# A change to a kernel

A Trainium2 kernel in raw Bass for eight cores. Each change is traced through the code before it is run; then its result is given, and at the end why.

## The inputs

From the reference program:

~~~python
D_MODEL = 2048
BATCH = 4
SEQ = 4096
DEPTH = 1
MEM_LEN = 256
POOL_WIDTH = D_MODEL // 2
POOL_WINDOWS = (2, 4, 8, 16)
POOL_GROUPS = len(POOL_WINDOWS)
POOL_GROUP_DIM = POOL_WIDTH // POOL_GROUPS
SGU_WIDTH = D_MODEL // 2
SGU_CHUNK = 128
SGU_HEADS = 8
SGU_HEAD_DIM = SGU_WIDTH // SGU_HEADS
XATTN_HEADS = 4
XATTN_HEAD_DIM = D_MODEL // 8
XATTN_WIDTH = XATTN_HEADS * XATTN_HEAD_DIM
BRANCH_WIDTHS = (POOL_WIDTH, SGU_WIDTH, XATTN_WIDTH)
MIX_WIDTH = POOL_WIDTH + SGU_WIDTH + XATTN_WIDTH
IN_SPLITS = (POOL_WIDTH, POOL_WIDTH, SGU_WIDTH, SGU_WIDTH, SGU_WIDTH, XATTN_WIDTH, XATTN_WIDTH)
IN_WIDTH = sum(IN_SPLITS)
EPS = 1e-6
kernel_name = "hybrid_pool_sgu_memxattn_layer"
def setup_inputs(seed: int = 0) -> dict:
    key = jax.random.key(seed)
    ks = jax.random.split(key, 16)
    f32 = jnp.float32
    nrm = lambda k, shape, s: jax.random.normal(k, shape, f32) * s
    return {
        "x": nrm(ks[0], (BATCH, SEQ, D_MODEL), 1.0),
        "mem": nrm(ks[1], (BATCH, MEM_LEN, D_MODEL), 1.0),
        "norm_pre": 1.0 + nrm(ks[2], (DEPTH, D_MODEL), 0.05),
        "w_in": nrm(ks[3], (DEPTH, D_MODEL, IN_WIDTH), D_MODEL ** -0.5),
        "pool_w": nrm(ks[4], (DEPTH, POOL_GROUPS, POOL_GROUP_DIM, POOL_GROUP_DIM), POOL_GROUP_DIM ** -0.5),
        "pool_scale": 1.0 + nrm(ks[5], (DEPTH, POOL_WIDTH), 0.1),
        "sgu_ln_g": 1.0 + nrm(ks[6], (DEPTH, SGU_WIDTH), 0.05),
        "sgu_ln_b": nrm(ks[7], (DEPTH, SGU_WIDTH), 0.02),
        "sgu_w": nrm(ks[8], (DEPTH, SGU_HEADS, SGU_CHUNK, SGU_CHUNK), SGU_CHUNK ** -0.5),
        "sgu_b": 1.0 + nrm(ks[9], (DEPTH, SGU_HEADS, SGU_CHUNK), 0.1),
        "mem_norm": 1.0 + nrm(ks[10], (D_MODEL,), 0.05),
        "w_kv": nrm(ks[11], (DEPTH, D_MODEL, 2 * XATTN_WIDTH), D_MODEL ** -0.5),
        "branch_norm": 1.0 + nrm(ks[12], (DEPTH, MIX_WIDTH), 0.05),
        "w_out": nrm(ks[13], (DEPTH, MIX_WIDTH, D_MODEL), MIX_WIDTH ** -0.5),
        "norm_post": 1.0 + nrm(ks[14], (DEPTH, D_MODEL), 0.05),
    }
~~~

## The kernel

This version passes the check below. Parts that the changes do not touch are left out, as marked.

~~~python
import numpy as np
import ml_dtypes
from contextlib import ExitStack
import concourse.bass as bass
import concourse.mybir as mybir
from concourse.bass_utils import run_bass_kernel_spmd
F32 = mybir.dt.float32
BF16 = mybir.dt.bfloat16
AF = mybir.ActivationFunctionType
ALU = mybir.AluOpType
AX = mybir.AxisListType
class Buf:
    __slots__ = ("name", "wtok", "rtoks")
    def __init__(self, name):
        self.name = name
        self.wtok = None
        self.rtoks = {}
class Prog:
# ... lines 19 to 23 left out
    def _newtok(self, sem, inc):
        self.count[sem] = self.count.get(sem, 0) + inc
        return (sem, self.count[sem])
    def op(self, eng, fn, reads=(), writes=(), waits=(), dma_sem=None, signal=True, first_waits_only=False):
        w = {}
        def add(t):
            if t is None:
                return
            s, v = t
            if w.get(s, 0) < v:
                w[s] = v
        for t in waits:
            add(t)
        for b in reads:
            add(b.wtok)
        for b in writes:
            add(b.wtok)
            for s, v in b.rtoks.items():
                add((s, v))
        tok = None
        if dma_sem is not None:
            tok = self._newtok(dma_sem, 16)
            self.is_dma_sem.add(dma_sem)
        elif signal:
            tok = self._newtok("e_" + eng, 1)
        self.lists[eng].append((fn, sorted(w.items()), tok))
        if tok is not None:
            for b in reads:
                if b.rtoks.get(tok[0], 0) < tok[1]:
                    b.rtoks[tok[0]] = tok[1]
            for b in writes:
                b.wtok = tok
                b.rtoks = {}
        return tok
    def group(self, eng, fns, reads=(), writes=(), waits=()):
        n = len(fns)
        if n == 1:
            return self.op(eng, fns[0], reads, writes, waits=waits)
        w = {}
        def add(t):
            if t is None:
                return
            s, v = t
            if w.get(s, 0) < v:
                w[s] = v
        for t in waits:
            add(t)
        for b in reads:
            add(b.wtok)
        for b in writes:
            add(b.wtok)
            for s, v in b.rtoks.items():
                add((s, v))
        self.lists[eng].append((fns[0], sorted(w.items()), None))
        for f in fns[1:-1]:
            self.lists[eng].append((f, [], None))
        tok = self._newtok("e_" + eng, 1)
        self.lists[eng].append((fns[-1], [], tok))
        for b in reads:
            if b.rtoks.get(tok[0], 0) < tok[1]:
                b.rtoks[tok[0]] = tok[1]
        for b in writes:
            b.wtok = tok
            b.rtoks = {}
        return tok
# ... lines 89 to 92 left out
    def emit(self, nc, block, sems):
        engmap = {"pe": block.tensor, "act": block.scalar, "dve": block.vector,
                  "pool": block.gpsimd, "sp": block.sync}
        for e in self.ENG:
            lst = self.lists[e]
            own = "e_" + e
            def body(eng, lst=lst, own=own, e=e):
                seen = {}
                for fn, waits, tok in lst:
                    for s, v in waits:
# ... lines 103 to 108 left out
                    if fn is None:
                        continue
                    ins = fn(eng)
                    if tok is not None:
                        ins.then_inc(sems[tok[0]], 16 if tok[0] in self.is_dma_sem else 1)
            engmap[e](body)
D = 2048
TC = 2048
NTT = TC // 128
# ... lines 118 to 122 left out
PG_B = 8192
W_KEYS = []
# ... lines 125 to 130 left out
for _i in range(8):
    W_KEYS.append(("kv", _i))
for _d in range(4):
    for _b in range(3):
        W_KEYS.append(("wo", _d, _b))
W_INDEX = {k: i for i, k in enumerate(W_KEYS)}
def build_program():
    nc = bass.Bass("TRN2", target_bir_lowering=False)
    P = Prog()
# ... lines 140 to 154 stand in the diff
    y_d = nc.dram_tensor("y_scr", [12, 128, 4096], BF16, kind="Internal").ap()
    es = ExitStack()
    def sb(name, shape, dt):
        return es.enter_context(nc.sbuf_tensor(name, list(shape), dt))
# ... lines 159 to 176 stand in the diff
        return memf[:, off // 4:off // 4 + n]
    hist = [dict() for _ in range(NPG)]
    live = [[] for _ in range(NPG)]
    used = [False] * NPG
    free = []
    def take(*pages):
        for p in pages:
            assert not used[p], p
            used[p] = True
            if p in free:
                free.remove(p)
    def nbuf(name, *pages):
        b = Buf(name)
        for p in pages:
            assert used[p], (name, p)
            for s, v in hist[p].items():
                if b.rtoks.get(s, 0) < v:
                    b.rtoks[s] = v
            live[p].append(b)
        return b
    def drop(*pages, dyn=True):
        for p in pages:
            assert used[p], p
            for b in live[p]:
                toks = list(b.rtoks.items())
                if b.wtok is not None:
                    toks.append(b.wtok)
                for s, v in toks:
                    if hist[p].get(s, 0) < v:
                        hist[p][s] = v
            live[p] = []
            used[p] = False
            if dyn:
                free.append(p)
    def dyn():
        p = free.pop(0)
        assert not used[p]
        used[p] = True
        return p
    ST_SSX, ST_RSX, ST_VS, ST_VQ, ST_VM, ST_VR, ST_VT = 0, 20, 40, 56, 72, 88, 104
    ST_RBR, ST_MX, ST_NB, ST_RI, ST_RS, ST_SO, ST_FO, ST_FR = 120, 168, 176, 184, 192, 256, 320, 336
# ... lines 218 to 225 stand in the diff
    bank_free = [1, 2, 3, 4, 5, 6, 7]
    def balloc():
        return bank_free.pop(0)
    def bfree(*bs):
        for b in bs:
            assert b not in bank_free
            bank_free.append(b)
    def bpair():
        best = min((b for b in (1, 3, 5) if b in bank_free and b + 1 in bank_free),
                   key=lambda b: max(bank_free.index(b), bank_free.index(b + 1)))
# ... lines 236 to 240 left out
    def tr(out, in_):
        return lambda e: e.transpose(out, in_, ident[:])
    def psb(b, lo=0, hi=512):
        return ps[:, b, lo:hi]
    def psb_bf(b):
        return ps[:, b, :].bitcast(BF16)
    def dma_sp(out, in_, reads=(), writes=(), sem=None, waits=()):
        return P.op("sp", lambda e: e.dma_start(out=out, in_=in_), reads, writes, waits=waits, dma_sem=sem)
    def dma_pool(out, in_, reads=(), writes=(), sem=None, waits=()):
        return P.op("pool", lambda e: e.dma_start(out=out, in_=in_), reads, writes, waits=waits, dma_sem=sem)
    def page_bf(p):
        return vb(p * PG_B, 4096)
    def page_f(p):
        return vf(p * PG_B, 2048)
    HT = [(2 * tb, 2 * tb + 1) for tb in range(4)]
    VN = [12, 13, 14, 15]
    PB = 22
    PS0, PS1 = 23, 24
    take(*range(0, 8))
    take(*VN)
    take(PB, PS0, PS1)
    free.extend([8, 9, 10, 11, 16, 17, 18, 19, 20, 21])
    wpage = {}
    stream = [("v", 0, 0), ("v", 0, 1), ("v", 1, 0), ("v", 1, 1)]
    for j in range(4):
        stream += [("gb", j), ("u", j)]
    for g in range(4):
        stream += [("xa", g), ("ga", g)]
        if g == 0:
            stream += [("kv", 0)]
        if g == 1:
            stream += [("kv", 1), ("kv", 2), ("kv", 3)]
        if g == 2:
            stream += [("kv", 4), ("kv", 5), ("kv", 6), ("kv", 7)]
# ... lines 275 to 288 stand in the diff
        return page_bf(wpage[key][0]).rearrange("p (k c) -> p k c", k=16)
    def w8(key):
        return page_bf(wpage[key][0]).rearrange("p (k c) -> p k c", k=8)
    def wbuf(key):
        return wpage[key][1]
    def wdone(*keys):
        for k in keys:
            p, _ = wpage.pop(k)
            drop(p)
    hT_b = [[nbuf("hT%d_%d" % (tt, hf), HT[tt // 4][hf]) for hf in range(2)] for tt in range(NTT)]
    hTh_b = Buf("hTh")
    hTv = [[page_bf(HT[tb][hf]).rearrange("p (k t) -> p k t", k=8) for hf in range(2)] for tb in range(4)]
    def hT_k(tb, k):
        return hTv[tb][k // 8][:, k % 8, :]
    def hT_bufs(tb):
# ... lines 304 to 359 stand in the diff
    wsT_b, tsg_b, junk_b = nbuf("wsT", PB), nbuf("tsg", PB), nbuf("junk", PB)
    small_b = Buf("small")
# ... lines 362 to 399 stand in the diff
        bks = [bank[b], bank[b + 1]]
        stb = Buf("st_ln")
        P.op("act", lambda e: e.activation(out=junk, in_=pv, func=AF.Identity, scale=-1.0 / 1024,
                                           accum_out=sc(ST_VS + tt)), reads=bks, writes=[stb, junk_b])
        P.op("act", lambda e: e.activation(out=junk, in_=pv, func=AF.Square, scale=1.0 / 32,
                                           accum_out=sc(ST_VQ + tt)), reads=bks, writes=[stb, junk_b])
        P.op("dve", lambda e: e.tensor_tensor(out=sc(ST_VT + tt), in0=sc(ST_VS + tt), in1=sc(ST_VS + tt),
                                              op=ALU.mult), reads=[stb], writes=[stb])
# ... lines 408 to 453 stand in the diff
        wt["p"] = p
        wt["b"] = [nbuf("wtmp", p), nbuf("triu", p)]
        dma_sp(vf(p * PG_B, 1024), sgu_wt_d, writes=[wt["b"][0]], sem="d_m0")
        dma_sp(vf(p * PG_B + 4096, 128), triu_d, writes=[wt["b"][1]], sem="d_m1")
        dma_sp(tsg.rearrange("p h t -> p (h t)"), sgu_b_d.partition_broadcast(128), writes=[tsg_b], sem="d_c5")
    def sgu_mask():
        p = wt["p"]
        wtmp = vf(p * PG_B, 1024).rearrange("p (h t) -> p h t", h=8)
        triu = vf(p * PG_B + 4096, 128)
        P.op("dve", lambda e: e.tensor_tensor(out=wsT, in0=wtmp,
                                              in1=triu.rearrange("p (h t) -> p h t", h=1).to_broadcast([128, 8, 128]),
                                              op=ALU.mult), reads=wt["b"], writes=[wsT_b])
        drop(p)
    def sgu_bias(half, b):
        fns = [mm(psb(b, q * 128, (q + 1) * 128), ones_bf[:], wsT[:, half * 4 + q, :], True, True)
               for q in range(4)]
        P.group("pe", fns, reads=[wsT_b, stat_b], writes=[bank[b]])
        for q in range(4):
            h = half * 4 + q
# ... lines 473 to 523 stand in the diff
        if tt in (8, 9):
            sgu_bias(tt - 8, v_bank(tt + 3, 1))
    wdone(("v", 0, 0), ("v", 0, 1), ("v", 1, 0), ("v", 1, 1))
    drop(PS0, PS1, dyn=False)
    take(PS0, PS1)
    SG = PS0 * PG_B
    tmp_v = [vf(SG + i * 2048, 512) for i in range(3)]
    sil_v = [vf(SG + 6144 + i * 2048, 512) for i in range(3)]
    sq_v = [vb(SG + 12288 + i * 1024, 512) for i in range(3)]
    def stg_buf(name, off, nbytes):
        return nbuf(name, *range((SG + off) // PG_B, (SG + off + nbytes - 1) // PG_B + 1))
    tmp_b = [stg_buf("tmp%d" % i, i * 2048, 2048) for i in range(3)]
    sil_b = [stg_buf("sil%d" % i, 6144 + i * 2048, 2048) for i in range(3)]
    sq_b = [stg_buf("sq%d" % i, 12288 + i * 1024, 1024) for i in range(3)]
    ring_p = dyn()
    ring_b = [nbuf("yr%d" % i, ring_p) for i in range(8)]
    pump(keep=2, cap=6)
    ssb = bank[0]
    P.op("dve", lambda e: e.memset(ps[:, 0, 0:64], 0.0), writes=[ssb])
    rr = {"y": 0, "c": 0, "d": 0, "sm": 0, "rs": 0, "ring": 0}
    pend = []
    ystore = {}
    def flush_ss(keep=0):
        while len(pend) > keep:
            pend.pop(0)()
    def finish_y(br, ch, tb, pre_fn, pre_reads):
        flush_ss(keep=1)
# ... lines 551 to 555 left out
        tmp, sq = tmp_v[i], sq_v[i]
        yv = vb(ring_p * PG_B + r * 1024, 512)
# ... lines 558 to 560 left out
        tok = dma_sp(y_d[tb * 3 + br][:, ch * 512:(ch + 1) * 512], yv, reads=[ring_b[r]], sem="d_y%d" % r)
        ystore.setdefault((tb, br), []).append(tok)
        P.op("act", lambda e: e.activation(out=sq, in_=tmp, func=AF.Square), reads=[tmp_b[i]], writes=[sq_b[i]])
        def ss_group():
            fns = []
            for q in range(4):
                col = br * 16 + tb * 4 + q
# ... lines 568 to 579 left out
    def proj(key, col0, tb, b):
        W = w16(key)
        fns = [mm(psb(b), W[:, k, col0:col0 + 128], hT_k(tb, k), k == 0, k == 15) for k in range(16)]
# ... lines 583 to 588 left out
    def b_block(h, tb):
# ... lines 590 to 597 left out
        fns = [mm(psb(bz, q * 128, (q + 1) * 128), vn_v(tb * 4 + q)[:, h * 128:(h + 1) * 128], wsT[:, h, :],
# ... lines 599 to 602 left out
        flush_ss(keep=1)
        i = rr["y"] % 3
        P.op("dve", lambda e: e.scalar_tensor_tensor(out=tmp_v[i].rearrange("p (q t) -> p q t", q=4),
                                                     in0=psb(bz).rearrange("p (q t) -> p q t", q=4),
                                                     scalar=lng[:, h:h + 1],
                                                     in1=tsg[:, h:h + 1, :].to_broadcast([128, 4, 128]),
                                                     op0=ALU.mult, op1=ALU.add),
             reads=[bank[bz], tsg_b, small_b], writes=[tmp_b[i]])
        bfree(bu, bz)
        finish_y(1, h, tb, lambda e, tmp: e.tensor_tensor(out=tmp, in0=tmp, in1=sil_v[si], op=ALU.mult),
                 [sil_b[si], tmp_b[i]])
    for h in range(8):
        for tb in range(NTB):
            b_block(h, tb)
            if h == 7:
                drop(VN[tb], dyn=False)
        if h % 2 == 1:
            wdone(("u", h // 2), ("gb", h // 2))
        pump(keep=1, cap=6 if h < 5 else 5)
    drop(PB, dyn=False)
    free.append(PB)
    free.append(VN[3])
    A0 = VN[0]
    take(A0, A0 + 1, A0 + 2)
    AB = A0 * PG_B
    def a_buf(name, off, nbytes):
        return nbuf(name, *range((AB + off) // PG_B, (AB + off + nbytes - 1) // PG_B + 1))
    XB = 2112
    X_v = [[vf(AB + (cc * 2 + s) * XB, 528) for s in range(2)] for cc in range(2)]
    X_b = [[a_buf("X%d%d" % (cc, s), (cc * 2 + s) * XB, XB) for s in range(2)] for cc in range(2)]
    S_v = [vf(AB + (4 + s) * XB, 528) for s in range(2)]
    S_b = [a_buf("S%d" % s, (4 + s) * XB, XB) for s in range(2)]
    D0 = 6 * XB
    d_v = [vb(AB + D0 + i * 1024, 512) for i in range(4)]
    d_b = [a_buf("d%d" % i, D0 + i * 1024, 1024) for i in range(4)]
    PW0 = D0 + 4096
    poolw = vb(AB + PW0, 2048).rearrange("p (g c d) -> p g c d", g=4, c=2)
# ... lines 640 to 664 stand in the diff
    kv_b = nbuf("kv", kv_p)
    def kv_block(j):
        W = w16(("kv", j))
        mb = [b for l in memn_b for b in l]
        for q in range(2):
            b = balloc()
            if j < 4:
                fns = [mm(psb(b, 0, 256), W[:, k, q * 128:(q + 1) * 128], memnT[:, k, :], k == 0, k == 15)
                       for k in range(16)]
                P.group("pe", fns, reads=[wbuf(("kv", j))] + mb, writes=[bank[b]])
                copy_alt(q, kT[:, j * 2 + q, :], psb(b, 0, 256), [bank[b]], [kv_b])
            else:
                fns = [mm(psb(b, 0, 256), memnT[:, k, q * 128:(q + 1) * 128], W[:, k, :], k == 0, k == 15)
                       for k in range(16)]
                P.group("pe", fns, reads=[wbuf(("kv", j))] + mb, writes=[bank[b]])
                copy_alt(q, vmem[:, q, (j - 4) * 256:(j - 3) * 256], psb(b, 0, 256), [bank[b]], [kv_b])
            bfree(b)
        wdone(("kv", j))
    a_pend = []
    def a_second(g, tb, dsl, sis):
        for dc in range(2):
            by = balloc()
            fns = [mm(psb(by), poolw[:, g, cc, dc * 128:(dc + 1) * 128], d_v[dsl[cc]], cc == 0, cc == 1)
                   for cc in range(2)]
            P.group("pe", fns, reads=[poolw_b, d_b[dsl[0]], d_b[dsl[1]]], writes=[bank[by]])
            ch = g * 2 + dc
            si = sis[dc]
            finish_y(0, ch, tb, lambda e, tmp, by=by, ch=ch, si=si: e.scalar_tensor_tensor(
                out=tmp, in0=psb(by), scalar=pscale[:, ch:ch + 1], in1=sil_v[si], op0=ALU.mult, op1=ALU.mult),
                [bank[by], psc_b, sil_b[si]])
            bfree(by)
    def a_block(g, tb):
# ... lines 697 to 699 left out
        for cc in range(2):
            X, Xb = X_v[cc][s], X_b[cc][s]
            Xp, Xpb = X_v[cc][1 - s], X_b[cc][1 - s]
            if tb == 0:
                W = w16(("xa", g))
                b = balloc()
                fns = [mm(psb(b, 0, 16), W[:, k, cc * 128:(cc + 1) * 128], hTh[:, k, :], k == 0, k == 15)
# ... lines 707 to 719 left out
            while step < w:
                o, ob = S_v[z % 2], S_b[z % 2]
                lo = 16 if step * 2 == w else step * 2
                P.op("dve", lambda e, o=o, cur=cur, lo=lo, step=step: e.tensor_tensor(
                    out=o[:, lo:528], in0=cur[:, lo:528], in1=cur[:, lo - step:528 - step], op=ALU.add),
# ... lines 725 to 730 left out
            P.op("dve", lambda e, cur=cur, X=X, di=di: e.scalar_tensor_tensor(
                out=d_v[di], in0=cur[:, 16:528], scalar=1.0 / w, in1=X[:, 16:528], op0=ALU.mult,
                op1=ALU.subtract), reads=[curb, Xb], writes=[d_b[di]])
            if tb == 0:
                P.op("dve", lambda e, cur=cur, g=g: e.tensor_tensor(
                    out=cur[:, 16:32], in0=cur[:, 16:32], in1=cinv[:, g * 16:(g + 1) * 16], op=ALU.mult),
                    reads=[curb, cinv_b], writes=[curb])
                P.op("dve", lambda e, cur=cur, X=X, di=di: e.tensor_tensor(
                    out=d_v[di][:, 0:16], in0=cur[:, 16:32], in1=X[:, 16:32], op=ALU.subtract),
# ... lines 740 to 744 left out
        for dc in range(2):
            bg = balloc()
            proj(("ga", g), dc * 128, tb, bg)
            bgs.append(bg)
        sis = [silu_of(bg) for bg in bgs]
        bfree(*bgs)
        a_pend.append((g, tb, dsl, sis))
    kvn = 0
    for g in range(4):
        for tb in range(NTB):
            a_block(g, tb)
            if g == 0 and tb < 2:
                mem_a(tb)
# ... lines 758 to 764 stand in the diff
                    kvn += 1
                    if kvn == 8:
                        drop(memn_p)
            if tb == 3:
                wdone(("xa", g), ("ga", g))
            pump(keep=0, cap=6)
    assert kvn == 8
    def wo_load(db):
        for br in range(3):
            load_w(("wo", db, br))
    ypage = {}
    def y_load(tb):
        for br in range(3):
            p = dyn()
            b = nbuf("y%d%d" % (tb, br), p)
            dma_sp(page_bf(p), y_d[tb * 3 + br], writes=[b], sem="d_ps%d" % p, waits=ystore[(tb, br)])
# ... lines 781 to 784 left out
    def c_setup():
        drop(A0, A0 + 1, A0 + 2, dyn=False)
# ... lines 787 to 790 left out
        C0["p_b"] = [a_buf("sp%d" % i, 6144 + i * 1024, 1024) for i in range(4)]
        C0["pn_b"] = [a_buf("spn%d" % i, 10240 + i * 512, 512) for i in range(4)]
    cd_v = [vb(AB + i * 1024, 512) for i in range(4)]
    pt_v = vb(AB + 4096, 1024).rearrange("p (m t) -> p m t", m=2)
    sp_v = [vf(AB + 6144 + i * 1024, 256) for i in range(4)]
    spn_v = [vb(AB + 10240 + i * 512, 256) for i in range(4)]
# ... lines 797 to 813 left out
    def c_1b(n):
# ... lines 815 to 819 left out
        stb = Buf("st_sm")
# ... lines 821 to 823 left out
        for q in range(4):
            b = bp + q // 2
            so = psb(b, (q % 2) * 256, (q % 2) * 256 + 256)
            fns = [mm(so, cd_v[qsl[dc]][:, q * 128:(q + 1) * 128], kT[:, hh * 2 + dc, :], dc == 0, dc == 1)
# ... lines 828 to 839 left out
        for q in range(4):
            P.op("act", lambda e, so=sos[q], q=q: e.activation(
                out=sp_v[q], in_=so, func=AF.Exp, bias=sc(ST_NB + k4 + q), scale=1.0 / 16,
                accum_out=sc(rs0 + q)), reads=[bank[bp + q // 2], kb], writes=[C0["p_b"][q], stb])
# ... lines 844 to 850 left out
    def c_2(n):
# ... lines 852 to 859 left out
        for q in range(4):
            fns = [tr(ptv[:, mc, q * 128:(q + 1) * 128], spn_v[q][:, mc * 128:(mc + 1) * 128])
# ... lines 862 to 867 left out
    def c_3(n):
        hh, tb = blocks[n]
        for dc in range(2):
            bo = balloc()
            c0 = hh * 256 + dc * 128
            fns = [mm(psb(bo), vmem[:, mc, c0:c0 + 128], pt_v[:, mc, :], mc == 0, mc == 1) for mc in range(2)]
# ... lines 874 to 883 left out
    pump(keep=0, cap=6)
    rbr_b = [Buf("rbr%d" % tb) for tb in range(4)]
    def branch_rstd(tb):
        v = stat[:, ST_RBR:ST_RBR + 48].rearrange("p (b t) -> p b t", b=3)[:, :, tb * 4:tb * 4 + 4]
        s = ps[:, 0, 0:48].rearrange("p (b t) -> p b t", b=3)[:, :, tb * 4:tb * 4 + 4]
        rstd_of(v, s, rbr_b[tb], [ssb])
# ... lines 890 to 892 left out
    def take_orow(tt):
        p = dyn()
        orow[tt] = (p, [nbuf("or%d_%d" % (tt, db), p) for db in range(4)], nbuf("orr%d" % tt, p))
    def load_xres(tt):
        p = dyn()
        b = nbuf("xr%d" % tt, p)
        dma_sp(page_f(p), x_d[tt * 128:(tt + 1) * 128, :], writes=[b], sem="d_ps%d" % p)
        xres[tt] = (p, b)
    def wo_unit(tt, db):
        tb = tt // 4
        p, obs, _ = orow[tt]
        ov = page_f(p)[:, db * 512:(db + 1) * 512]
        bks = []
        for br in range(3):
            b = balloc()
            yv = page_bf(ypage[(tb, br)][0]).rearrange("p (c t) -> p c t", c=8)
            Wo = w8(("wo", db, br))
            fns = [mm(psb(b), yv[:, q, (tt % 4) * 128:(tt % 4 + 1) * 128], Wo[:, q, :], q == 0, q == 7)
                   for q in range(8)]
            P.group("pe", fns, reads=[ypage[(tb, br)][1], wbuf(("wo", db, br))], writes=[bank[b]])
            bks.append(b)
        rc = ST_RBR + tt
        P.op("act", lambda e: e.activation(out=ov, in_=psb(bks[0]), func=AF.Identity, scale=sc(rc)),
             reads=[bank[bks[0]], rbr_b[tb]], writes=[obs[db]])
        for br in (1, 2):
            P.op("dve", lambda e, br=br: e.scalar_tensor_tensor(
                out=ov, in0=psb(bks[br]), scalar=sc(rc + br * 16), in1=ov, op0=ALU.mult, op1=ALU.add),
                reads=[bank[bks[br]], rbr_b[tb], obs[db]], writes=[obs[db]])
# ... lines 921 to 927 stand in the diff
    so_b = [Buf("so%d" % t) for t in range(NTT)]
    def wo_final(tt, last=False):
        p, obs, _ = orow[tt]
        stf = Buf("stf")
        c0 = ST_SO + tt * 4
        P.op("dve", lambda e: e.reduce_sum(out=sc(ST_FO + tt), in_=stat[:, c0:c0 + 4], axis=AX.X),
             reads=[so_b[tt]], writes=[stf])
        rstd_of(sc(ST_FR + tt), sc(ST_FO + tt), stf)
        xp, xb = xres[tt]
        n = 4 if last else 1
        w = 2048 // n
        rows = out_d[tt * 128:(tt + 1) * 128, :]
        for q in range(n):
            o = page_f(p)[:, q * w:(q + 1) * w]
            xv = page_f(xp)[:, q * w:(q + 1) * w]
            ob = obs if n == 1 else [obs[q]]
            P.op("dve", lambda e, o=o, xv=xv: e.scalar_tensor_tensor(out=o, in0=o, scalar=sc(ST_FR + tt), in1=xv,
                                                                     op0=ALU.mult, op1=ALU.add),
                 reads=[stf, xb] + ob, writes=ob)
            dma_sp(rows[:, q * w:(q + 1) * w], o, reads=ob, sem="d_o%d_%d" % (tt % 4, q))
        drop(p, xp)
# ... lines 949 to 979 left out
    dma_sp(page_f(gp["p"]), norm_post_d.partition_broadcast(128), writes=[gp["b"]], sem="d_g")
# ... lines 981 to 985 left out
    for db in range(4):
        for tt in range(4):
            if db == 0:
                take_orow(tt)
            wo_unit(tt, db)
            if db == 0 and tt == 3:
                y_load(1)
            if db == 3:
                wo_final(tt)
                load_xres(tt + 2)
    for br in range(3):
        drop(ypage.pop((0, br))[0])
    for tt in range(4, NTT):
# ... lines 999 to 1001 left out
        for db in range(4):
            wo_unit(tt, db)
        wo_final(tt, last=tt == NTT - 1)
        if tt + 2 < NTT:
            load_xres(tt + 2)
        if tt % 4 == 3:
            for br in range(3):
                drop(ypage.pop((tt // 4, br))[0])
# ... lines 1010 to 1012 left out
    with nc.allow_non_contiguous_dma(reason="tiny per-partition parameter vectors"):
        with nc.Block() as block:
            P.emit(nc, block, sems)
    es.close()
    return nc
_CACHE = {}
def _cinv(half):
    cv = np.zeros((4, 16), np.float32)
    for g, w in enumerate(POOL_WINDOWS):
# ... lines 1022 to 1030 stand in the diff
    s = np.arange(128)[:, None]
    t = np.arange(128)[None, :]
    c["c_triu"] = (s <= t).astype(np.float32)
    return c
def _w_pages(w_in, w_kv, w_out):
    base = {"u": C_U, "gb": C_GB, "xa": C_XA, "ga": C_GA, "q": C_Q, "gc": C_GC}
    out = np.empty((len(W_KEYS), 128, 4096), np.float32)
    for i, k in enumerate(W_KEYS):
        if k[0] == "v":
            blk = w_in[k[2] * 1024:(k[2] + 1) * 1024, C_V + k[1] * 512:C_V + (k[1] + 1) * 512]
            n = 8
        elif k[0] == "kv":
            blk = w_kv[:, k[1] * 256:(k[1] + 1) * 256]
            n = 16
        elif k[0] == "wo":
# ... lines 1046 to 1050 left out
            n = 16
        out[i] = blk.reshape(n, 128, 4096 // n).transpose(1, 0, 2).reshape(128, 4096)
    return out
def kernel(x, mem, norm_pre, w_in, pool_w, pool_scale, sgu_ln_g, sgu_ln_b, sgu_w, sgu_b,
           mem_norm, w_kv, branch_norm, w_out, norm_post):
    f = lambda a: np.ascontiguousarray(np.asarray(a), dtype=np.float32)
    x, mem = f(x), f(mem)
    if "nc" not in _CACHE:
        _CACHE["nc"] = build_program()
# ... lines 1060 to 1082 stand in the diff
    res = run_bass_kernel_spmd(nc, in_maps, core_ids=list(range(8)))
    out = np.empty((4, 4096, D), np.float32)
    for c in range(8):
        b, half = c // 2, c % 2
        out[b, half * TC:(half + 1) * TC] = res.results[c]["out"]
    return out
~~~

## The check

Each version is built for the chip and then run in the instruction-level simulator with its race detector on. The run must end, and the outputs must be finite and agree with the reference within bounds. A version can fail by a data race, a semaphore race, a deadlock, NaN or inf, wrong values, a read of memory that it has not written, or a refusal by the build. The simulator fills memory that was never written with NaN and refuses most reads of bytes that still belong to an earlier tile.

## Change 1, to the kernel above

~~~diff
--- before.py
+++ after.py
@@ -140,15 +140,16 @@
     def din(name, shape, dt=F32):
         return nc.dram_tensor(name, list(shape), dt, kind="ExternalInput").ap()
     x_d = din("x", [TC, D])
-    xt_d = din("x_t", [NTT, 128, 2048])
-    xht_d = din("xh_t", [128, 256])
-    memt_d = din("mem_t", [2, 128, 2048])
+    xh_d = din("xh", [16, D])
+    mem_d = din("mem", [256, D])
+    norm_pre_d = din("norm_pre", [1, D])
+    mem_norm_d = din("mem_norm", [D])
     wp_d = din("w_pages", [len(W_KEYS), 128, 4096])
     norm_post_d = din("norm_post", [D])
     pool_w_d = din("pool_w", [128, 2048])
     sgu_wt_d = din("sgu_wt", [128, 1024])
     sgu_b_d = din("sgu_b", [1024])
-    small_d = din("small", [128, 144])
+    small_d = din("small", [128, 112])
     ident_d = din("c_ident", [128, 128], BF16)
     triu_d = din("c_triu", [128, 128])
     out_d = nc.dram_tensor("out", [TC, D], F32, kind="ExternalOutput").ap()
@@ -159,18 +160,16 @@
     mem = sb("mem_pages", [128, NPG * 4096], BF16)
     ident = sb("ident", [128, 128], BF16)
     ones_bf = sb("ones_bf", [128, 128], BF16)
-    ones_f = sb("ones_f", [128, 128], F32)
     oss = sb("oss", [128, 8], BF16)
-    small = sb("small_c", [128, 144], F32)
-    nrm = sb("nrm", [128, 512], F32)
+    small = sb("small_c", [128, 112], F32)
+    jk = sb("jk", [128, 512], BF16)
+    jk_v, jk_b = jk[:], Buf("jk")
     hTh = sb("hT_halo", [128, 16, 16], BF16)
-    stat = sb("stat", [128, 896], F32)
-    jk_v = nrm[:].bitcast(BF16)[:, 0:512]
+    stat = sb("stat", [128, 512], F32)
     ps = es.enter_context(nc.psum_tensor("ps", [128, 8, 512], F32))
     memf = mem[:].bitcast(F32)
-    gpre, gmem = small[:, 0:16], small[:, 16:32]
-    lng, lnb = small[:, 32:40], small[:, 40:48]
-    gbr, pscale, cinv = small[:, 48:72], small[:, 72:80], small[:, 80:144]
+    lng, lnb = small[:, 0:8], small[:, 8:16]
+    gbr, pscale, cinv = small[:, 16:40], small[:, 40:48], small[:, 48:112]
     def vb(off, n):
         return mem[:, off // 2:off // 2 + n]
     def vf(off, n):
@@ -218,8 +217,8 @@
     ST_EPS = 383
     def sc(i):
         return stat[:, i:i + 1]
-    def rstd_of(out, in_, stb, extra_reads=()):
-        P.op("act", lambda e: e.activation(out=out, in_=in_, func=AF.Sqrt, bias=sc(ST_EPS)),
+    def rstd_of(out, in_, stb, extra_reads=(), np=128):
+        P.op("act", lambda e: e.activation(out=out, in_=in_, func=AF.Sqrt, bias=stat[0:np, ST_EPS:ST_EPS + 1]),
              reads=[stb] + list(extra_reads), writes=[stb])
         P.op("dve", lambda e: e.reciprocal(out=out, in_=out), reads=[stb], writes=[stb])
     bank = [Buf("bank%d" % i) for i in range(8)]
@@ -275,14 +274,22 @@
     for h in range(4):
         stream += [("q", h), ("gc", h)]
     snext = {"i": 0}
-    def load_w(key):
+    def load_w(key, waits=()):
         p = dyn()
+        if key[0] == "v":
+            bs = [nbuf("w%s%d" % (key, i), p) for i in range(2)]
+            for i in range(2):
+                c = slice(i * 2048, (i + 1) * 2048)
+                dma_pool(page_bf(p)[:, c], wp_d[W_INDEX[key]][:, c], writes=[bs[i]],
+                         sem=("d_pg%d", "d_ph%d")[i] % p, waits=waits)
+            wpage[key] = (p, bs)
+            return
         b = nbuf("w" + str(key), p)
         dma_pool(page_bf(p), wp_d[W_INDEX[key]], writes=[b], sem="d_pg%d" % p)
         wpage[key] = (p, b)
-    def pump(n=99, keep=0, cap=99):
+    def pump(n=99, keep=0, cap=99, waits=()):
         while n > 0 and snext["i"] < len(stream) and len(free) > keep and len(wpage) < cap:
-            load_w(stream[snext["i"]])
+            load_w(stream[snext["i"]], waits)
             snext["i"] += 1
             n -= 1
     def w16(key):
@@ -304,56 +311,48 @@
         return [hT_b[tt][hf] for tt in range(tb * 4, tb * 4 + 4) for hf in range(2)]
     NX = 4
     xt_p, xt_b = {}, {}
-    sq_p, sqx_b = {}, {}
-    r_b = [Buf("nr0"), Buf("nr1")]
-    rs_b = [Buf("nrs0"), Buf("nrs1")]
-    def nt_load(i, src, split=False, waits=()):
+    gain = {}
+    def nt_load(i, rows, np=128, waits=()):
         s = i % NX
-        xt = page_f(xt_p[s])
-        if split:
-            for h in range(2):
-                dma_sp(xt[:, h * 1024:(h + 1) * 1024], src[:, h * 1024:(h + 1) * 1024], writes=[xt_b[s][h]],
-                       sem="d_xt%d%d" % (s, h), waits=waits)
-        else:
-            dma_sp(xt, src, writes=xt_b[s], sem="d_xt%d0" % s, waits=waits)
-    def nt_square(i, split=False, pool=True):
-        s, z = i % NX, i % 2
-        xt, sq, sqb = page_f(xt_p[s]), page_f(sq_p[z]), sqx_b[z]
-        if split:
-            for h in range(2):
-                P.op("act", lambda e, h=h: e.activation(out=sq[:, h * 1024:(h + 1) * 1024],
-                                                        in_=xt[:, h * 1024:(h + 1) * 1024], func=AF.Square),
-                     reads=[xt_b[s][h]], writes=[sqb[h]])
-        else:
-            P.op("act", lambda e: e.activation(out=sq, in_=xt, func=AF.Square), reads=xt_b[s], writes=sqb)
-        n = 16
-        if pool:
-            P.op("pool", lambda e: e.tensor_tensor(out=sq[:, 0:1024], in0=sq[:, 0:1024], in1=sq[:, 1024:2048],
-                                                   op=ALU.add), reads=sqb, writes=[sqb[0]])
-            n = 8
-        r = nrm[:, z * 128:(z + 1) * 128]
-        P.op("dve", lambda e: e.tensor_reduce(out=r, in_=sq[:, 0:n * 128].rearrange("p (k t) -> p t k", k=n),
-                                              axis=AX.X, op=ALU.add),
-             reads=[sqb[0]] if pool else sqb, writes=[r_b[z]])
-    def nt_sum(i, b):
-        z = i % 2
-        P.op("pe", lambda e: e.matmul(psb(b, 0, 128), lhsT=ones_f[:], rhs=nrm[:, z * 128:(z + 1) * 128],
-                                      start=True, stop=True), reads=[r_b[z], stat_b], writes=[bank[b]])
-    def nt_scale(i, b, g, dest, dest_bufs):
-        s, z = i % NX, i % 2
-        xt = page_f(xt_p[s])
-        rs = nrm[:, 256 + z * 128:256 + (z + 1) * 128]
-        rstd_of(rs, psb(b, 0, 128), rs_b[z], [bank[b]])
-        for k in range(16):
-            P.op("dve", lambda e, k=k: e.scalar_tensor_tensor(
-                out=dest(k), in0=xt[:, k * 128:(k + 1) * 128], scalar=g[:, k:k + 1], in1=rs, op0=ALU.mult,
-                op1=ALU.mult), reads=[xt_b[s][k // 8], rs_b[z], small_b], writes=[dest_bufs[k // 8]],
-                signal=k % 8 == 7)
+        dma_sp(page_f(xt_p[s])[0:np], rows, writes=[xt_b[s]], sem="d_xt%d" % s, waits=waits)
+    def xs_view(i):
+        return vb(gain["xs_p"] * PG_B + (i % 2) * 4096, 2048)
+    def nt_a(i, col, np=128):
+        s = i % NX
+        xt, xs, xb, xsb = page_f(xt_p[s])[0:np], xs_view(i)[0:np], xt_b[s], gain["xs_b"][i % 2]
+        stb = Buf("st_x")
+        c = stat[0:np, col:col + 1]
+        P.op("act", lambda e: e.activation(out=xs, in_=xt, func=AF.Square, scale=D ** -0.5, accum_out=c),
+             reads=[xb], writes=[xsb, stb])
+        rstd_of(c, c, stb, np=np)
+        gv = page_f(gain["p"])[0:np]
+        P.op("dve", lambda e: e.scalar_tensor_tensor(out=xs, in0=xt, scalar=c, in1=gv, op0=ALU.mult,
+                                                     op1=ALU.mult),
+             reads=[xb, gain["b"], stb], writes=[xsb])
+    def nt_pe(i, dests, dest_bufs, banks):
+        xsb, xs = gain["xs_b"][i % 2], xs_view(i)
+        for half in range(2):
+            b = banks[half]
+            pv = psb_bf(b)
+            fns = [tr(pv[:, j * 128:(j + 1) * 128], xs[:, (half * 8 + j) * 128:(half * 8 + j + 1) * 128])
+                   for j in range(8)]
+            P.group("pe", fns, reads=[xsb, id_b], writes=[bank[b]])
+            s = pv.rearrange("p (k t) -> p k t", k=8)
+            if half == 0:
+                P.op("act", lambda e, s=s, d=dests[0]: e.copy(out=d, in_=s), reads=[bank[b]],
+                     writes=[dest_bufs[0]])
+            else:
+                P.op("dve", lambda e, s=s, d=dests[1]: e.tensor_copy(out=d, in_=s), reads=[bank[b]],
+                     writes=[dest_bufs[1]])
+    def nt_dma(i, out, dest_bufs, np=128):
+        xs = xs_view(i)[0:np]
+        P.op("sp", lambda e: e.dma_start_transpose(out=out, in_=xs), reads=[gain["xs_b"][i % 2]],
+             writes=dest_bufs, dma_sem="d_tr")
     id_b = Buf("ident")
     stat_b = Buf("stat0")
-    sq_p[0], sq_p[1] = PS0, PS1
-    for z in range(2):
-        sqx_b[z] = [nbuf("sqx%d%d" % (z, h), sq_p[z]) for h in range(2)]
+    gain["p"], gain["xs_p"] = PS0, PS1
+    gain["b"] = nbuf("gain", PS0)
+    gain["xs_b"] = [nbuf("xs0", PS1), nbuf("xs1", PS1)]
     wsT = vb(PB * PG_B, 1024).rearrange("p (h t) -> p h t", h=8)
     tsg = vf(PB * PG_B + 2048, 1024).rearrange("p (h t) -> p h t", h=8)
     junk = vb(PB * PG_B + 6144, 1024)
@@ -362,38 +361,60 @@
     gbr_b = cinv_b = psc_b = small_b
     for s in range(NX):
         xt_p[s] = dyn()
-        xt_b[s] = [nbuf("xt%d%d" % (s, h), xt_p[s]) for h in range(2)]
-    nt_load(0, xt_d[0], split=True)
-    pump(4)
+        xt_b[s] = nbuf("xt%d" % s, xt_p[s])
+    grow, grow_b = vf(VN[0] * PG_B, 2048)[0:1], nbuf("grow", VN[0])
+    one_row = stat[0:1, 384:512]
+    def xrows(i):
+        return x_d[i * 128:(i + 1) * 128, :]
+    dma_sp(grow, norm_pre_d, writes=[grow_b], sem="d_g")
+    nt_load(0, xrows(0))
+    dma_sp(ident[:], ident_d, writes=[id_b], sem="d_c1")
+    for i in range(1, 4):
+        nt_load(i, xrows(i))
+    pump(4, waits=[xt_b[2].wtok])
     dma_sp(small[:], small_d, writes=[small_b], sem="d_c0")
-    nt_load(1, xt_d[1], split=True)
-    nt_load(2, xt_d[2])
-    nt_load(3, xt_d[3])
-    P.op("dve", lambda e: e.memset(ones_f[:], 1.0 / D), writes=[stat_b])
+    P.op("dve", lambda e: e.memset(one_row, 1.0), writes=[stat_b])
     P.op("dve", lambda e: e.memset(stat[:, 0:384], 0.0), writes=[stat_b])
     P.op("dve", lambda e: e.memset(sc(ST_EPS), EPS), writes=[stat_b])
     P.op("dve", lambda e: e.memset(ones_bf[:], 1.0), writes=[stat_b])
     P.op("dve", lambda e: e.memset(oss[:], 1.0 / 1024), writes=[stat_b])
     P.op("act", lambda e: e.activation(out=stat[:, 382:383], in_=stat[:, 381:382], func=AF.Sqrt),
          reads=[stat_b], writes=[stat_b])
+    for q in range(4):
+        P.op("pe", lambda e, q=q: e.matmul(psb(q), lhsT=one_row, rhs=grow[:, q * 512:(q + 1) * 512], start=True,
+                                           stop=True), reads=[grow_b, stat_b], writes=[bank[q]])
+        P.op("dve", lambda e, q=q: e.tensor_copy(out=page_f(PS0)[:, q * 512:(q + 1) * 512], in_=psb(q)),
+             reads=[bank[q]], writes=[gain["b"]])
     vn_b = [nbuf("vn%d" % tt, VN[tt // 4]) for tt in range(NTT)]
     def vn_v(tt):
         return vb(VN[tt // 4] * PG_B + (tt % 4) * 2048, 1024)
     def v_bank(tt, hf):
         return (tt % 4) * 2 + hf
-    def v_mm(tt, hf, kh):
+    def v_mm(tt, hf, kh, part=None):
         b = v_bank(tt, hf)
         W = w8(("v", hf, kh))
+        ks = range(8) if part is None else range(part * 4, part * 4 + 4)
         fns = [mm(psb(b), hTv[tt // 4][kh][:, k, (tt % 4) * 128:(tt % 4 + 1) * 128], W[:, k, :],
-                  kh == 0 and k == 0, kh == 1 and k == 7) for k in range(8)]
-        P.group("pe", fns, reads=[wbuf(("v", hf, kh)), hT_b[tt][kh]], writes=[bank[b]])
-    def x_sq(i, split=False, pool=True):
-        nt_square(i, split, pool)
-    def x_sum(i):
-        nt_sum(i, v_bank(i, 1))
-    def x_scale(i):
-        hv = hTv[i // 4]
-        nt_scale(i, v_bank(i, 1), gpre, lambda k: hv[k // 8][:, k % 8, (i % 4) * 128:(i % 4 + 1) * 128], hT_b[i])
+                  kh == 0 and k == 0, kh == 1 and k == 7) for k in ks]
+        wb = wbuf(("v", hf, kh))
+        P.group("pe", fns, reads=(wb if part is None else [wb[part]]) + [hT_b[tt][kh]], writes=[bank[b]])
+    def x_a(i):
+        nt_a(i, ST_SSX + i, 16 if i == NTT else 128)
+    def x_pe(i):
+        nt_pe(i, [hTv[i // 4][hf][:, :, (i % 4) * 128:(i % 4 + 1) * 128] for hf in range(2)], hT_b[i],
+              [v_bank(i, 0), v_bank(i, 1)])
+    def x_dma(i):
+        if i == NTT:
+            nt_dma(i, hTh[:], [hTh_b], 16)
+            return
+        p = HT[i // 4][0]
+        both = vb(p * PG_B, 8192).rearrange("p (k t) -> p k t", k=16)
+        nt_dma(i, both[:, :, (i % 4) * 128:(i % 4 + 1) * 128], hT_b[i])
+    def x_load(i, waits=()):
+        if i < NTT:
+            nt_load(i, xrows(i), waits=waits)
+        elif i == NTT:
+            nt_load(i, xh_d, 16, waits)
     def v_ln(tt):
         b = v_bank(tt, 0)
         pv = ps[:, b:b + 2, :].rearrange("p a c -> p (a c)")
@@ -408,46 +429,40 @@
         P.op("dve", lambda e: e.tensor_tensor(out=sc(ST_VR + tt), in0=sc(ST_VQ + tt), in1=sc(ST_VT + tt),
                                               op=ALU.subtract), reads=[stb], writes=[stb])
         rstd_of(sc(ST_VR + tt), sc(ST_VR + tt), stb)
-        P.op("dve", lambda e: e.tensor_tensor(out=sc(ST_VM + tt), in0=sc(ST_VS + tt), in1=sc(ST_VR + tt),
-                                              op=ALU.mult), reads=[stb], writes=[stb])
-        P.op("act", lambda e: e.activation(out=vn_v(tt), in_=pv, func=AF.Identity, scale=sc(ST_VR + tt),
-                                           bias=sc(ST_VM + tt)), reads=bks + [stb], writes=[vn_b[tt]])
-    W3, W4 = wbuf(("v", 1, 0)), wbuf(("v", 1, 1))
-    x_sq(0, split=True, pool=False)
-    x_sum(0)
-    x_scale(0)
-    x_sq(1, split=True)
-    v_mm(0, 0, 0)
-    x_sum(1)
-    x_scale(1)
-    x_sq(2)
-    v_mm(1, 0, 0)
-    v_mm(0, 0, 1)
-    v_mm(1, 0, 1)
-    x_sum(2)
-    x_scale(2)
-    x_sq(3)
-    v_mm(2, 0, 0)
-    v_mm(2, 0, 1)
-    x_sum(3)
-    x_scale(3)
-    v_mm(3, 0, 0)
-    v_mm(3, 0, 1)
-    dma_sp(ident[:], ident_d, writes=[id_b], sem="d_c1")
-    nt_load(4, xt_d[4], waits=[W3.wtok])
-    nt_load(5, xt_d[5], waits=[W4.wtok])
+        P.op("dve", lambda e: e.tensor_scalar(out=vn_v(tt), in0=pv, scalar1=sc(ST_VS + tt),
+                                              scalar2=sc(ST_VR + tt), op0=ALU.add, op1=ALU.mult),
+             reads=bks + [stb], writes=[vn_b[tt]])
+    W2, W3, W4 = wbuf(("v", 0, 1)), wbuf(("v", 1, 0)), wbuf(("v", 1, 1))
+    x_a(0)
+    x_a(1)
+    x_pe(0)
+    x_a(2)
+    x_pe(1)
+    x_a(3)
+    x_pe(2)
+    x_load(4, [W2[1].wtok])
+    for tt in range(3):
+        v_mm(tt, 0, 0, 0)
+    x_pe(3)
+    v_mm(3, 0, 0, 0)
     for tt in range(4):
-        v_mm(tt, 1, 0)
-    x_sq(4)
+        v_mm(tt, 0, 0, 1)
+    x_load(5, [W3[1].wtok])
+    x_a(4)
+    x_dma(4)
+    x_load(6, [W4[1].wtok])
+    x_a(5)
+    x_dma(5)
+    x_load(7)
+    for hf, kh in ((0, 1), (1, 0)):
+        for part in range(2):
+            for tt in range(4):
+                v_mm(tt, hf, kh, part)
     for tt in range(4):
-        v_mm(tt, 1, 1)
+        v_mm(tt, 1, 1, 0)
+    for tt in range(4):
+        v_mm(tt, 1, 1, 1)
         v_ln(tt)
-        if tt == 2:
-            x_sum(4)
-            x_scale(4)
-    x_sq(5)
-    nt_load(6, xt_d[6])
-    nt_load(7, xt_d[7])
     wt = {}
     def sgu_load():
         p = dyn()
@@ -473,51 +488,24 @@
             P.op("dve", lambda e, q=q, h=h: e.scalar_tensor_tensor(
                 out=tsg[:, h, :], in0=psb(b, q * 128, (q + 1) * 128), scalar=lnb[:, h:h + 1], in1=tsg[:, h, :],
                 op0=ALU.mult, op1=ALU.add), reads=[bank[b], tsg_b, small_b], writes=[tsg_b])
-    xh_v, sh_v = stat[:, 384:640], stat[:, 640:896]
-    xh_b, sh_b = Buf("xh"), Buf("sh")
-    def halo_sq():
-        P.op("act", lambda e: e.activation(out=sh_v, in_=xh_v, func=AF.Square), reads=[xh_b], writes=[sh_b])
-        P.op("dve", lambda e: e.tensor_reduce(out=nrm[:, 0:16], in_=sh_v.rearrange("p (k t) -> p t k", k=16),
-                                              axis=AX.X, op=ALU.add), reads=[sh_b], writes=[r_b[0]])
-    def halo_scale(b):
-        P.op("pe", lambda e: e.matmul(psb(b, 0, 16), lhsT=ones_f[:], rhs=nrm[:, 0:16], start=True, stop=True),
-             reads=[r_b[0], stat_b], writes=[bank[b]])
-        rstd_of(nrm[:, 256:272], psb(b, 0, 16), rs_b[0], [bank[b]])
-        P.op("dve", lambda e: e.tensor_tensor(
-            out=sh_v.rearrange("p (k t) -> p k t", k=16), in0=xh_v.rearrange("p (k t) -> p k t", k=16),
-            in1=gpre.rearrange("p (k t) -> p k t", t=1).to_broadcast([128, 16, 16]), op=ALU.mult),
-            reads=[xh_b, small_b], writes=[sh_b])
-        P.op("dve", lambda e: e.tensor_tensor(
-            out=hTh[:], in0=sh_v.rearrange("p (k t) -> p k t", k=16),
-            in1=nrm[:, 256:272].rearrange("p (k t) -> p k t", k=1).to_broadcast([128, 16, 16]), op=ALU.mult),
-            reads=[sh_b, rs_b[0]], writes=[hTh_b])
     for tt in range(4, NTT):
         v_mm(tt, 0, 0)
         v_mm(tt, 0, 1)
-        if tt == 4:
-            x_sum(5)
-            x_scale(5)
-            x_sq(6)
-        if tt + 2 < NTT:
-            x_sum(tt + 2)
-            x_scale(tt + 2)
-        elif tt + 2 == NTT:
-            halo_scale(v_bank(tt + 2, 1))
+        if tt + 2 <= NTT:
+            x_a(tt + 2)
+            x_dma(tt + 2)
         v_mm(tt, 1, 0)
         v_mm(tt, 1, 1)
         v_ln(tt)
-        if tt + 3 < NTT:
-            x_sq(tt + 3)
-        elif tt + 3 == NTT:
-            halo_sq()
-        if tt + 4 < NTT:
-            nt_load(tt + 4, xt_d[tt + 4])
-        else:
+        if tt + 4 <= NTT:
+            x_load(tt + 4)
+        if tt + 4 > NTT:
             drop(xt_p[tt % NX])
+            if tt == NTT - 1:
+                drop(xt_p[0])
             pump(1)
         if tt == 5:
             sgu_load()
-            dma_sp(xh_v, xht_d, writes=[xh_b], sem="d_c2")
         if tt == 7:
             sgu_mask()
             pump(1)
@@ -640,25 +628,24 @@
     poolw_b = a_buf("poolw", PW0, 4096)
     dma_pool(vb(AB + PW0, 2048), pool_w_d, writes=[poolw_b], sem="d_m2")
     xm_p = [dyn(), dyn()]
-    sqm_p = dyn()
+    gain["p"] = dyn()
+    gain["b"] = nbuf("gainm", gain["p"])
+    gain["xs_p"] = dyn()
+    gain["xs_b"] = [nbuf("xs0m", gain["xs_p"]), nbuf("xs1m", gain["xs_p"])]
     for i in range(2):
         xt_p[i] = xm_p[i]
-        xt_b[i] = [nbuf("xm%d%d" % (i, h), xm_p[i]) for h in range(2)]
-        sq_p[i] = sqm_p
-    sqx_b[0] = sqx_b[1] = [nbuf("sqm%d" % h, sqm_p) for h in range(2)]
+        xt_b[i] = nbuf("xm%d" % i, xm_p[i])
+    dma_sp(page_f(gain["p"]), mem_norm_d.partition_broadcast(128), writes=[gain["b"]], sem="d_g")
     memn_p = dyn()
     memnT = page_bf(memn_p).rearrange("p (k m) -> p k m", k=16)
-    memn_b = [[nbuf("memn%d%d" % (m, hf), memn_p) for hf in range(2)] for m in range(2)]
+    memn_b = [[nbuf("memn%d" % m, memn_p)] for m in range(2)]
     pump(keep=1, cap=5)
     def mem_a(m):
-        nt_square(m)
+        nt_a(m, ST_SSX + 17 + m)
     def mem_b(m):
-        b = balloc()
-        nt_sum(m, b)
-        nt_scale(m, b, gmem, lambda k: memnT[:, k, m * 128:(m + 1) * 128], memn_b[m])
-        bfree(b)
-    nt_load(0, memt_d[0])
-    nt_load(1, memt_d[1])
+        nt_dma(m, memnT[:, :, m * 128:(m + 1) * 128], memn_b[m])
+    nt_load(0, mem_d[0:128])
+    nt_load(1, mem_d[128:256])
     kv_p = dyn()
     kT = vb(kv_p * PG_B, 2048).rearrange("p (c m) -> p c m", c=8)
     vmem = vb(kv_p * PG_B + 4096, 2048).rearrange("p (m c) -> p m c", m=2)
@@ -758,7 +745,7 @@
             if g == 0 and tb == 2:
                 mem_b(0)
                 mem_b(1)
-                drop(xm_p[0], xm_p[1], sqm_p)
+                drop(xm_p[0], xm_p[1], gain["p"], gain["xs_p"])
             if (g, tb) >= (1, 0) and kvn < 8 and (g < 3 or kvn < 8):
                 if (g * 4 + tb) % 3 != 2 or g == 3:
                     kv_block(kvn)
@@ -921,7 +908,7 @@
         bfree(*bks)
         so = ST_SO + tt * 4 + db
         P.op("act", lambda e: e.activation(out=jk_v, in_=ov, func=AF.Square, scale=D ** -0.5, accum_out=sc(so)),
-             reads=[obs[db]], writes=r_b + [so_b[tt]])
+             reads=[obs[db]], writes=[jk_b, so_b[tt]])
         gv = page_f(gp["p"])[:, db * 512:(db + 1) * 512]
         P.op("pool", lambda e: e.tensor_tensor(out=ov, in0=ov, in1=gv, op=ALU.mult),
              reads=[obs[db], gp["b"]], writes=[obs[db]])
@@ -1022,9 +1009,6 @@
         cnt = np.minimum(np.arange(16) + 1, w) if half == 0 else np.full(16, w)
         cv[g] = 1.0 / cnt
     return np.broadcast_to(cv.reshape(1, 64), (128, 64))
-def _fm(a):
-    n, d = a.shape
-    return np.ascontiguousarray(a.reshape(n // 128, 128, 16, 128).transpose(0, 3, 2, 1).reshape(n // 128, 128, 2048))
 def _consts():
     c = {}
     c["c_ident"] = np.eye(128, dtype=np.float32).astype(ml_dtypes.bfloat16)
@@ -1060,23 +1044,21 @@
     nc = _CACHE["nc"]
     shared = {
         "w_pages": _w_pages(f(w_in)[0], f(w_kv)[0], f(w_out)[0]),
+        "norm_pre": f(norm_pre)[0].reshape(1, D), "mem_norm": f(mem_norm).reshape(D),
         "norm_post": f(norm_post)[0].reshape(D),
         "pool_w": f(f(pool_w)[0].reshape(4, 2, 128, 256).transpose(2, 0, 1, 3).reshape(128, 2048)),
         "sgu_wt": f(f(sgu_w)[0].transpose(2, 0, 1).reshape(128, 1024)),
         "sgu_b": f(sgu_b)[0].reshape(1024),
     }
-    cols = np.concatenate([f(norm_pre)[0].reshape(16, 128).T, f(mem_norm).reshape(16, 128).T,
-                           f(sgu_ln_g)[0].reshape(8, 128).T, f(sgu_ln_b)[0].reshape(8, 128).T,
+    cols = np.concatenate([f(sgu_ln_g)[0].reshape(8, 128).T, f(sgu_ln_b)[0].reshape(8, 128).T,
                            f(branch_norm)[0].reshape(24, 128).T, f(pool_scale)[0].reshape(8, 128).T], axis=1)
     in_maps = []
     for c in range(8):
         b, half = c // 2, c % 2
         m = dict(shared)
         m["x"] = x[b, half * TC:(half + 1) * TC]
-        m["x_t"] = _fm(m["x"])
-        hal = x[b, TC - 16:TC] if half == 1 else np.zeros((16, D), np.float32)
-        m["xh_t"] = f(hal.reshape(16, 16, 128).transpose(2, 1, 0).reshape(128, 256))
-        m["mem_t"] = _fm(mem[b])
+        m["xh"] = x[b, TC - 16:TC] if half == 1 else np.zeros((16, D), np.float32)
+        m["mem"] = mem[b]
         m["small"] = f(np.concatenate([cols, _cinv(half)], axis=1))
         m.update(_consts())
         in_maps.append(m)
~~~

### Trace

1. Hunks in order.
- Inputs: `xh` [16,2048], `mem`, `norm_pre`, `mem_norm` replace the host-transposed arrays; `small` has 112 columns.
- SBUF: `ones_f` and `nrm` go; `jk` with `jk_b`; `stat` has 512 columns; `small` slices shift by 32.
- `rstd_of` gains `np`.
- `load_w`: "v" pages load in two halves on `d_pg%d` and `d_ph%d`; `pump` passes `waits`.
- `nt_load`, `nt_a`, `nt_pe`, `nt_dma`: token-major normalisation, PE transposes, DMA transposes on `d_tr`; gain in PS0, `xs` in PS1.
- Start-up: `grow` in page 12, `one_row`, four K=1 matmuls into banks 0 to 3; `v_mm` parts; `x_a`, `x_pe`, `x_dma`, `x_load`.
- `v_ln` ends in a DVE `tensor_scalar`; new prologue order.
- Halo code removed; the loop handles i = 16; page drops change.
- Memory path: four `dyn()` pages plus `memn_p`, `d_g` reused, `mem_b` through `nt_dma`.
- Drop list; `jk_b` in `wo_unit`; `_fm` removed; host maps.

2. Layout. `cols` is 8+8+24+8 = 48 columns plus 64 of `_cinv`, 112 in all, matching the slices. Statistic columns `ST_SSX + i` run 0 to 16 and 17, 18 for memory, below `ST_RSX` = 20. `one_row` is columns 384 to 511; `ST_FR + 15` = 351 and `ST_EPS` = 383 lie below it. SBUF use shrinks.

3. Does the `stat` memset collide with `x_a(0)`? `nt_a` writes `stat[:, col]` under a fresh `stb` and does not name `stat_b`. ACT's earlier instruction, the Sqrt on `stat[:, 381:382]`, reads `stat_b`, so ACT waits there for the fifth memset token on `e_dve`; each memset writes `stat_b` and chains on the previous one. The Square of `x_a(0)` follows on the same ACT queue behind that wait, and the EPS bias read likewise. Closed.

4. Gain. `grow` is written on `d_g` = 16; each matmul reads `grow_b` and `stat_b`, fp32 [1,128] by [1,512], one bank each with `start=True`. The copies write `gain["b"]`, which `nt_a` reads. `vn_b` is made with `nbuf` after the matmuls, yet `nbuf` copies only `hist`, so it carries no `grow_b` token. Is `vn_v(0)` written while PE reads `grow`? `v_ln(0)` reads banks 0 and 1 and so waits for an `e_pe` count above the four gain matmuls, each of which signals. That wait covers all four. The second use of `d_g` (target 32) is issued on SP long after the first was consumed.

5. `nt_pe`. `x_pe(0)` uses banks 0 and 1, `x_pe(1)` 2 and 3, up to 6 and 7; eight bf16 transposes of 128 columns fill 2 KiB. ACT and DVE copy from different banks. `x_a(2)` rewrites `xs0` after `x_pe(0)` through `rtoks`. `v_mm(tt, 0, 0, 0)` opens bank 2·tt at k = 0, part 1 continues at k = 4 to 7, and (0,1) closes at k = 7; other banks' starts do not touch it. Page column k·512 puts k = 0 to 3 in half 0, as `wb[part]` names. The `tensor_scalar` gives (v − mean)·rstd, since `ST_VS` holds the negative mean, with one PSUM input. Sound.

6. `x_dma` addresses. `both` spans pages 2·tb and 2·tb+1, k = 16, t = 512, so k·512 elements agrees with `hTv`. All transposes come from SP, one stream, so the two-stream corruption does not arise. Whether the builder accepts an SBUF source with a 3-D destination is not settled: the Trainium skill does not say.

7. Page counts. `free` starts with ten pages; four go to `xt`, four to `pump(4)`, leaving 20 and 21. Drops occur for tt = 13, 14, 15 (slots 1, 2, 3) and slot 0 at tt = 15, after `x_a(16)` at tt = 14. Each slot is dropped once. The memory setup takes one page more than before; the total is not formed here.

8. The shared semaphore `d_tr`. Tokens: `x_dma(4)` gets 16, `x_dma(5)` 32, `x_dma(6)` 48, up to `x_dma(16)` 208, then `mem_b(0)` 224 and `mem_b(1)` 240. Is a second transpose ever issued before the first has landed? The waits of `x_dma(5)` come from `reads=[gain["xs_b"][1]]`, the DVE token of `x_a(5)`, and `writes=hT_b[5]`, which has no history. Between the two on SP stands `x_load(6, [W4[1].wtok])`, which waits for `d_ph` of page 19 and for the readers of `xt_b[2]`. `x_a(5)` waits for `x_load(5)` and for `x_pe(3)`, the last reader of `xs1`. None of these involves `d_tr`. So `x_dma(5)` is issued with `x_dma(4)` possibly in flight.

9. Who waits for 16? `v_mm(4, 0, 0)` reads `hT_b[4][0]`, token (`d_tr`, 16), on PE; `x_a(6)` overwrites `xs0`, whose `rtoks` hold (`d_tr`, 16), on ACT. The Trainium skill, "DMA: Bandwidth & Descriptors", states that each engine of a DMA adds its own +1, that completion is not FIFO per issuing engine, and that with two DMAs in flight on one semaphore the later one's increments can fill the earlier one's count. The value 16 can thus be made of increments from `x_dma(4)` and `x_dma(5)` together, and PE may read `hT` tile 4, or ACT overwrite `xs0`, early. This is a wait that different increments can meet.

10. The loop repeats it. At tt = 4, `x_dma(6)` follows `x_a(6)`, which waited for 16 only, while `v_mm(5, ...)` and `x_a(7)` wait for 32 with increments of `x_dma(6)` unordered. At tt = 9, `x_dma(11)` (128) is ordered only after 96, and the wait for 112 is open the same way. At the end `mem_b(0)` and `mem_b(1)` are issued back to back; `kv_block` reads both buffers and waits for the maximum, 240, which is a full count. The wait emission, lines 103 to 108, and the semaphore creation are left out; the printed `op` adds no wait on a DMA's own semaphore.

11. Other semaphores. `d_xt%d` has one per slot, and a reload waits on `xt_b[s].wtok` and its readers. `d_pg` and `d_ph` each carry one half. `jk_b` serialises the junk writes as `r_b` did.

12. Weighing. The arithmetic and the bank use trace correctly. The structural fault is `dma_sem="d_tr"` shared by transposes on alternating `xs` buffers: it is present on every schedule, first at the wait for 16 by `v_mm(4, 0, 0)` and `x_a(6)` against the increments of `x_dma(5)`. A refusal of the transposing DMA or a page shortage would come earlier but rests on nothing printed. The early reads of `hT` are consequences of the same wait. The expected first failure is a semaphore race on `d_tr`.

Verdict before the run: it fails with a semaphore race (chance of passing: 14 in 100).

### Result

The version failed with a semaphore race.

~~~text
SemaphoreRace: PE (I-263) waits for semaphore $146 d_tr >= 16, which can be met by SP (I-11054) (incremented it to 16) and also by SP (I-11060) (incremented it to 32): on hardware the wait may pass after either.
~~~

## Trying a fix

Steps 8 and 9 found it: PE's `I-263` wants `d_tr` >= 16, SP's `I-11054` reaches 16 and `I-11060` 32, the tokens of `x_dma(4)` and `x_dma(5)`. Each `xs` buffer needs its own semaphore, because its reuse already waits for the previous transpose; `mem_b` shares the slip.

~~~diff
--- before.py
+++ after.py
@@ -348,5 +348,5 @@
         xs = xs_view(i)[0:np]
         P.op("sp", lambda e: e.dma_start_transpose(out=out, in_=xs), reads=[gain["xs_b"][i % 2]],
-             writes=dest_bufs, dma_sem="d_tr")
+             writes=dest_bufs, dma_sem="d_tr%d" % (i % 2))
     id_b = Buf("ident")
     stat_b = Buf("stat0")
~~~

`x_dma(i)` follows `x_a(i)`, whose Square waits for `x_dma(i - 2)`, so each new increment comes after all counted ones. Before `mem_b`, the counts stand at 112 and 96; the `sq_b` buffers on PS1 inherit both, so ACT waits for them before `mem_a`. One more semaphore is used. A later fault that the first message hid, in the values or the reused `d_g`, remains the main risk. Chance of passing: 80 in 100.

The patched version passed the check.

The patched version passed; it was not run on a chip. The patch cures the fault: an increment for the other `xs` buffer can no longer fill a count. Both transposes may still be in flight, and nothing is given up but one more semaphore. "`mem_b` shares the slip" is too strong: it shares the name, but `kv_block` waits for 240, a full count. "whose Square waits for `x_dma(i - 2)`" holds from `x_dma(6)` on.

## Why change 1 failed

The rule comes from the Trainium skill, "DMA: Bandwidth & Descriptors": each SDMA engine adds its own +1, so a later DMA's increments can fill an earlier DMA's count; one semaphore per in-flight slot. Before the change no transposing DMA existed: DVE wrote the `hT` tiles, and PE waited for compute tokens on `e_dve`. On a chip PE could read a partly landed `hT` tile; the skill reports such stale reads on trn2 (this kernel on a chip: not run).

The trace in hindsight. Steps 8 and 9 decided it, and they hold. The counts 128, 208, 224 and 240 recount correctly. The first result settles step 6's doubt, since the build accepted the transposing DMA, and the patched version, with the same page handling, settles step 7's. Step 10 rested on the left-out wait emission; the message shows that it adds no wait of SP on `d_tr` between the two increments. The later open waits of step 10 are the same fault and go with the repair.

To carry over. When a change puts several DMAs under one semaphore name, check for each wait on a count whether the next DMA's issue is ordered after that wait or after all the increments that it counts. If it is ordered after neither, the wait can be met by mixed increments.
